# A change to a kernel

A Trainium2 kernel in raw Bass. Each change is traced through the code before it is run; then its result is given, and at the end why.

## The inputs

From the reference program:

~~~python
D_MODEL = 1024
BATCH = 1
SEQ = 512
DEPTH = 2
GRID_W = 64
CTX_LEN = 256
HEAD_DIM = 64
BRANCH_WIDTH = D_MODEL // 2
N_BRANCH = 4
NA_HEADS = BRANCH_WIDTH // HEAD_DIM
NA_KR = 8
NA_KC = 16
SW_HEADS = BRANCH_WIDTH // HEAD_DIM
SW_KV_HEADS = 2
SW_WINDOW = 128
SW_BLOCK = 128
GLA_HEADS = 4
GLA_DK = BRANCH_WIDTH // 2
GLA_DV = BRANCH_WIDTH
GLA_RANK = 16
GLA_TAU = 16.0
GLA_CHUNK = 64
HY_WIDTH = BRANCH_WIDTH
HY_CONV = 3
HY_EMB = 33
HY_FFN = 64
HY_TARGET = 1e-2
HY_FAST_PCT = 0.3
HY_SLOW_PCT = 1.5
ROPE_BASE = 10000.0
EPS = 1e-6
NEG_INF = -1e30
F32 = jnp.float32
IN_WIDTHS = (
    BRANCH_WIDTH, BRANCH_WIDTH, BRANCH_WIDTH, BRANCH_WIDTH,
    BRANCH_WIDTH, SW_KV_HEADS * HEAD_DIM, SW_KV_HEADS * HEAD_DIM, BRANCH_WIDTH,
    GLA_DK, GLA_DK, GLA_DV, GLA_RANK, GLA_RANK, BRANCH_WIDTH,
    3 * HY_WIDTH, BRANCH_WIDTH,
    N_BRANCH * D_MODEL,
)
IN_TOTAL = sum(IN_WIDTHS)
kernel_name = "hybrid_dit_parallel_mixers"
_drawn_inputs = setup_inputs
def setup_inputs(seed: int = 0) -> dict:
    key = jax.random.key(seed)
    ks = jax.random.split(key, 28)
    nrm = lambda k, shape, scale: jax.random.normal(k, shape, jnp.float32) * scale
    d = D_MODEL
    return {
        "x": nrm(ks[0], (BATCH, SEQ, d), 1.0),
        "c": nrm(ks[1], (BATCH, d), 1.0),
        "ctx": nrm(ks[2], (BATCH, CTX_LEN, d), 1.0),
        "c_ctx": nrm(ks[3], (d,), 1.0),
        "norm_w": 1.0 + nrm(ks[4], (DEPTH, d), 0.02),
        "w_mod": nrm(ks[5], (DEPTH, d, 3 * d), d ** -0.5),
        "b_mod": nrm(ks[6], (DEPTH, 3 * d), 0.01),
        "w_in": nrm(ks[7], (DEPTH, d, IN_TOTAL), d ** -0.5),
        "rpb": nrm(ks[8], (DEPTH, NA_HEADS, 2 * NA_KR - 1, 2 * NA_KC - 1), 0.5),
        "sink": nrm(ks[9], (DEPTH, SW_HEADS), 0.5),
        "w_alpha_up": nrm(ks[10], (DEPTH, 2, GLA_RANK, GLA_DK), GLA_RANK ** -0.5),
        "b_alpha": nrm(ks[11], (DEPTH, 2, GLA_DK), 0.1),
        "gla_norm_w": 1.0 + nrm(ks[12], (DEPTH, GLA_DV // GLA_HEADS), 0.02),
        "conv_w": nrm(ks[13], (DEPTH, HY_CONV, 3 * HY_WIDTH), HY_CONV ** -0.5),
        "conv_b": nrm(ks[14], (DEPTH, 3 * HY_WIDTH), 0.01),
        "filt_w1": nrm(ks[15], (DEPTH, HY_EMB, HY_FFN), HY_EMB ** -0.5),
        "filt_b1": nrm(ks[16], (DEPTH, HY_FFN), 0.1),
        "filt_w2": nrm(ks[17], (DEPTH, HY_FFN, HY_FFN), HY_FFN ** -0.5),
        "filt_b2": nrm(ks[18], (DEPTH, HY_FFN), 0.1),
        "filt_w3": nrm(ks[19], (DEPTH, HY_FFN, HY_FFN), HY_FFN ** -0.5),
        "filt_b3": nrm(ks[20], (DEPTH, HY_FFN), 0.1),
        "filt_freq": 1.0 + nrm(ks[21], (DEPTH, HY_FFN), 0.02),
        "filt_wout": nrm(ks[22], (DEPTH, HY_FFN, 2 * HY_WIDTH), HY_FFN ** -0.5),
        "filt_bias": nrm(ks[23], (DEPTH, HY_WIDTH), 0.5),
        "w_branch": nrm(ks[24], (DEPTH, N_BRANCH, BRANCH_WIDTH, d), BRANCH_WIDTH ** -0.5),
        "w_out": nrm(ks[25], (DEPTH, d, d), d ** -0.5),
        "final_norm_w": 1.0 + nrm(ks[26], (d,), 0.02),
    }
def setup_inputs(seed=0):
    import zlib
    import numpy as np
    out = dict(_drawn_inputs(seed))
    spreads = {}
    factors = {'b_mod': 2.842,
     'sink': 8.0,
     'b_alpha': 2.767,
     'gla_norm_w': 7.987,
     'conv_b': 22.799,
     'filt_freq': 8.0,
     'final_norm_w': 8.388,
     'rpb': 5.449}
    for name, (base, spread) in spreads.items():
        noise = np.random.default_rng([zlib.crc32(name.encode()), seed]).standard_normal(out[name].shape)
        drawn = base * np.exp(spread * noise) if base else spread * noise
        out[name] = __import__('jax').numpy.asarray(drawn.astype(out[name].dtype))
    for name, factor in factors.items():
        out[name] = (out[name] * factor).astype(out[name].dtype)
    return out
~~~

## The kernel

This version passes the check below. Parts that the changes do not touch are left out, as marked.

~~~python
import math
from contextlib import ExitStack
import numpy as np
import concourse.bass as bass
from concourse import mybir
F32 = mybir.dt.float32
F32R = mybir.dt.float32r
BF16 = mybir.dt.bfloat16
I32 = mybir.dt.int32
ALU = mybir.AluOpType
ACT = mybir.ActivationFunctionType
AX = mybir.AxisListType.X
D_MODEL, SEQ, CTX, DEPTH = 1024, 512, 256, 2
T = SEQ + CTX
KT = D_MODEL // 128
# ... lines 16 to 19 left out
EPS = 1e-6
# ... lines 21 to 30 left out
TILES = {
    "D": [("u", i, UH + 128 * i, False) for i in range(12)] + [("gd", i, GH + 128 * i, False) for i in range(4)],
    "C": [("lr", 0, LRF, True)] + [("kg", i, KG + 128 * i, True) for i in range(2)]
         + [("qg", i, QG + 128 * i, False) for i in range(2)] + [("vg", i, VG + 128 * i, True) for i in range(4)]
         + [("gg", i, GG + 128 * i, False) for i in range(4)],
    "A": [("ka", i, KA + 128 * i, True) for i in range(4)] + [("va", i, VA + 128 * i, True) for i in range(4)]
# ... lines 37 to 40 left out
MIXERS = ("D", "C", "A", "B")
BRANCH = {"A": 0, "B": 1, "C": 2, "D": 3}
# ... lines 43 to 60 stand in the diff
        order += [("proj", L, "out", m) for m in range(KT)]
    return order
ORDER = tile_order()
POS = {key: n for n, key in enumerate(ORDER)}
SPLITS = [key for key in ORDER if key[0] in ("proj", "gate")]
# ... lines 66 to 71 left out
X_AT = 13312
# ... lines 73 to 82 stand in the diff
FHF, FHB, FDEC = ZSPEC, ZSPEC + 2048, HV
# ... lines 84 to 92 stand in the diff
          bias, rope, rot, alpha_w, masks_f, masks_b, masks_u, x_mid, v_mid, out):
    with ExitStack() as ctx:
        def sb(name, shape, dt=F32):
            return ctx.enter_context(nc.sbuf_tensor(name, shape, dt))
        def sem(name):
            return ctx.enter_context(nc.semaphore(name))
        ar = sb("arena", [128, ARENA])
# ... lines 100 to 105 left out
        ones, ident = const_f[:, 0:128], const_f[:, 128:256]
        ident_b = sb("ident_b", [128, 128], BF16)
        bmask = sb("bmask", [128, 2, 128], BF16)
        cmask = sb("cmask", [128, 2, T], BF16)
        umask = sb("umask", [128, 2, 128], I32)
        alt = const_f[:, 256:257]
        rotm = sb("rotm", [128, 128])
        aw = sb("aw", [32, 512])
# ... lines 114 to 119 stand in the diff
        gend = sb("gend", [128, 2, 12])
        pf = ctx.enter_context(nc.psum_tensor("psum", [128, 8 * 512], F32))
        def at(off, *shape):
            n = int(np.prod(shape))
            v = ar[:, off:off + n]
            if len(shape) == 1:
                return v
            names = "abcd"[:len(shape)]
            return v.rearrange(f"p ({' '.join(names)}) -> p {' '.join(names)}",
                               **{k: s for k, s in zip(names, shape)})
        y = {b: at(Y_AT[b], 4, T) for b in MIXERS}
        slot_tile = ring[:, :, :].rearrange("p s (k m) -> p s k m", k=KT)
        slot_br = ring[:, :, :].rearrange("p s (b k m) -> p s b k m", b=2, k=4)
        ring_full = [sem(f"ring_full{s}") for s in range(SLOTS)]
        ring_read = [sem(f"ring_read{s}") for s in range(SLOTS)]
# ... lines 135 to 137 left out
        first_in = sem("first_in")
# ... lines 139 to 144 stand in the diff
        h_ready = sem("h_ready")
        v_tr = sem("v_tr")
        v_done = sem("v_done")
# ... lines 148 to 150 left out
        aw_in = sem("aw_in")
        x_in = sem("x_in")
        x_saved = sem("x_saved")
        tile_ready = sem("tile_ready")
        drained = [sem("drained0"), sem("drained1")]
        conv_ready = sem("conv_ready")
        dve_chain = sem("dve_chain")
# ... lines 158 to 163 left out
        norm_ps = sem("norm_ps")
        norm_ms = sem("norm_ms")
# ... lines 166 to 174 left out
        hy_out = sem("hy_out")
        gl_alpha = sem("gl_alpha")
        gl_z = sem("gl_z")
        gl_ln = sem("gl_ln")
# ... lines 179 to 184 stand in the diff
        gl_kv = sem("gl_kv")
        gl_state = sem("gl_state")
        gl_qk = sem("gl_qk")
        gl_at = sem("gl_at")
        gl_atc = sem("gl_atc")
# ... lines 190 to 195 stand in the diff
        vblk_in = sem("vblk_in")
# ... lines 197 to 220 left out
        def slot(key):
            return POS[key] % SLOTS
        def turns(key):
            return POS[key] // SLOTS + 1
        def wait_used(eng, key):
            if key[0] == "gate":
                eng.wait_ge(mg_unit, MG(key[1]) + 4 * key[2] + key[3] + 1)
            else:
                eng.wait_ge(tile_ready, tile_no[key[1:]] + 1)
        def next_split(key, ahead=2):
            n = SPLIT_NO[key] + ahead
# ... lines 232 to 238 stand in the diff
            return (t % 2) * 1024
        def wait_tile(eng, L, name, i):
            t = tile_no[L, name, i]
            eng.wait_ge(drained[t % 2], t // 2 + 1)
# ... lines 243 to 269 left out
        for L in range(DEPTH):
# ... lines 271 to 275 left out
        hy_runs = [(0, False), (0, True), (1, False)]
# ... lines 277 to 381 left out
        def _(pe):
# ... lines 383 to 396 stand in the diff
                return pe.matmul(out, w_lo[:, w, k, :], h_hi[:, k, src], start=False, stop=last)
            def transpose_values(L, mixer, what, i):
                n = value_no(L, what, i)
                wait_tile(pe, L, what, i)
                if n:
                    pe.wait_ge(v_done, n)
                v = at(VT_AT[mixer] + T * (n % 2), T)
                for tt in range(6):
# ... lines 405 to 411 stand in the diff
                    key = ("proj", L, what, i)
                    t = tile_no[L, what, i]
                    pe.wait_ge(ring_read[slot(key)], turns(key))
                    if t >= 2:
                        pe.wait_ge(drained[t % 2], t // 2)
                    for c0, c1 in ((0, SEQ), (SEQ, width(L, need))):
                        if c1 == c0:
                            continue
                        for k in range(KT):
                            if n == 0 and mixer == "D" and c0 == 0:
                                pe.wait_ge(h_ready, 2 * KT * L + k + 1)
                            mm = split_product(pf[:, pair(t) + c0:pair(t) + c1], SPLIT_NO[key] % 2, slice(c0, c1), k,
# ... lines 424 to 441 stand in the diff
                h3, wo = at(FH0, 512)[0:64, :], at(FWO, 1024)[0:64, :]
                if step < 3:
# ... lines 444 to 490 left out
            def hyena(run):
# ... lines 492 to 521 left out
                for cc in range(4):
                    if cc >= 2:
                        pe.wait_ge(hy_out, 4 * run + cc - 1)
                    for j in range(2 * nt):
# ... lines 526 to 558 stand in the diff
                        base = 2048 if d == 0 else 0
# ... lines 560 to 568 left out
                    for e in range(2):
                        rows = slice(64 * e, 64 * e + 64)
                        for d in range(2):
                            pe.wait_ge(gl_state, 2 * N + e + 1)
                            pe.wait_ge(gl_qk, 2 * N + d + 1)
                            base = (2048 if e == 0 else 0) + 1024 * d
                            for tt in range(nto):
                                mm = pe.matmul(pf[:, base + 128 * tt:base + 128 * tt + 128],
                                               E[rows, d, 1, 128 * tt:128 * tt + 128], E[rows, d, 0, 128 * tt:128 * tt + 128],
                                               start=True, stop=True)
# ... lines 579 to 585 stand in the diff
                        for tt in range(nto):
                            o = pf[:, base + 128 * tt:base + 128 * tt + 128]
                            pe.matmul(o, v[:, tt, vc], A[:, e, 0, 128 * tt:128 * tt + 128], start=True, stop=False)
                            pe.matmul(o, v[:, tt, vc], A[:, e, 1, 128 * tt:128 * tt + 128], start=False, stop=False)
                            for p in range(2):
                                for d in range(2):
                                    mm = pe.matmul(o[:, 64 * p:64 * p + 64], S[rows, d, state_slot(d, 2 * tt + p), :],
# ... lines 593 to 606 stand in the diff
# ... lines 607 to 751 left out
            for step in range(filter_steps(4)):
                filter_step(HYN[False], 0, step)
                mod_tile(*MOD_AT["start"][step], "start")
            barrier(pe, PH(0, "filter"))
# ... lines 756 to 761 stand in the diff
# ... lines 762 to 780 left out
        def _(act):
# ... lines 782 to 791 left out
            def drain(L, mixer):
                for n, (what, i, _, need) in enumerate(TILES[mixer]):
# ... lines 794 to 820 left out
                    else:
                        off = {"ka": AK, "qb": BQ, "kb": BK, "qg": GQ, "kg": GK}[what]
                        drain_tile(L, what, i, need, at(off + T * i, T)[:, 0:w], ACT.Copy,
# ... lines 824 to 829 stand in the diff
                if step < 3:
                    act.wait_ge(filt_dve, bd + step + 1)
# ... lines 832 to 852 left out
            def hyena(run):
# ... lines 854 to 862 left out
                for j in range(2 * c["nt"]):
# ... lines 864 to 901 stand in the diff
                u0 = unit0[L, mixer]
                p_at = AP_ if A else BTMP
# ... lines 904 to 967 left out
            for L in range(DEPTH):
# ... lines 969 to 974 left out
                barrier(act, PH(L, "D"))
                if L < DEPTH - 1:
                    for step in range(filter_steps(2)):
                        filter_step(HYN[True], 1, step)
                    hyena(2 * L + 1)
# ... lines 980 to 986 stand in the diff
                attention(L, "B")
                merge(L)
            for k in range(KT):
                wait_tile(act, DEPTH - 1, "out", k)
                act.activation(at(NSQ, KT, T)[:, k, 0:SEQ], at(X_AT, KT, T)[:, k, 0:SEQ], ACT.Square).then_inc(fin_sq, 1)
            act.wait_ge(norm_ms, DEPTH + 1)
            act.activation(at(MGATE, SEQ), at(MGATE, SEQ), ACT.Sqrt).then_inc(norm_rt, 1)
        @block.vector
        def _(dve):
            chain = [0]
            def link(ins):
                chain[0] += 1
                ins.then_inc(dve_chain, 1)
                dve.wait_ge(dve_chain, chain[0])
            def filter_step(c, run, step):
# ... lines 1002 to 1035 left out
                else:
# ... lines 1037 to 1045 left out
                    if j == 2 * nt - 1:
                        dve.wait_ge(filt_pe, bp + 3 + 6 * nt + 1)
                        dve.wait_ge(filt_dve, FD(run) + 3 + 4 * nt + 3)
                        dve.tensor_tensor(ks[0:1, nt, :], pf[0:1, 2048:2560], rl[0:1, :], ALU.mult).then_inc(filt_dve, 1)
            def low_part(n):
                key = SPLITS[n]
# ... lines 1052 to 1099 stand in the diff
                dst = (at(HX0, 4, T), at(HZ, 4, T), at(HV, 4, T))[i // 4][:, i % 4, :]
                src = pf[:, pair(t):pair(t) + T]
                dve.wait_ge(conv_ready, 12 * L + i + 1)
                for c0, c1 in segs:
                    ins = dve.scalar_tensor_tensor(dst[:, c0 + 1:c1], src[:, c0:c1 - 1], par[:, P_CW + i:P_CW + i + 1],
# ... lines 1105 to 1110 left out
            def project(L, mixer):
# ... lines 1112 to 1119 left out
                for j, (what, i, _, _) in enumerate(tiles):
# ... lines 1121 to 1123 left out
                    if what == "gd":
# ... lines 1125 to 1129 left out
                        dve.tensor_tensor(z, z, at(HV, 4, T)[:, i, 0:w], ALU.mult).then_inc(hy_z, 1)
                    if j >= 2 and tiles[j - 2][0] in VALUES:
# ... lines 1132 to 1137 stand in the diff
                        add_bias(0, 2 * KT, MOD_TILES)
            def hyena(run):
# ... lines 1140 to 1161 left out
                for cc in range(4):
                    dve.wait_ge(hy_inv, 4 * run + cc + 1)
                    zz, xx, yy = z[:, cc, c0:c0 + n], x0[:, cc, c0:c0 + n], y["D"][:, cc, c0:c0 + n]
                    dve.scalar_tensor_tensor(zz, zz, par[:, P_FB + cc:P_FB + cc + 1],
                                             pf[:, 512 * (4 + cc % 2):512 * (4 + cc % 2) + n], ALU.mult, ALU.add)\
                        .then_inc(hy_out, 1)
# ... lines 1168 to 1211 stand in the diff
                        for s in range(11):
                            n = chunk_at(d, s)
                            kv = pf[:, base + 1024 * (n % 2) + 128 * (n // 2):base + 1024 * (n % 2) + 128 * (n // 2) + 128]
                            ins = dve.scalar_tensor_tensor(S[:, d, s + 1, :], S[:, d, s, :], gend[:, d, n:n + 1], kv,
# ... lines 1216 to 1219 left out
                    for e in range(2):
                        for d in range(2):
                            dve.wait_ge(gl_at, 4 * N + 2 * e + d + 1)
                            base = (2048 if e == 0 else 0) + 1024 * d
# ... lines 1224 to 1241 stand in the diff
                dve.wait_ge(rope_in, 16 * (L + 1))
# ... lines 1243 to 1321 left out
            def merge(L):
# ... lines 1323 to 1350 left out
                for m in range(KT):
# ... lines 1352 to 1355 left out
                    for c, (c0, c1) in enumerate(((0, SEQ), (SEQ, w))):
                        if c1 > c0:
                            ins = dve.scalar_tensor_tensor(x[:, m, c0:c1], pf[:, pair(t) + c0:pair(t) + c1],
# ... lines 1359 to 1361 left out
                dve.memset(rmx[:, 2 + i:3 + i], 0.0).then_inc(mg_prod, 1)
# ... lines 1363 to 1368 stand in the diff
                    dve.wait_ge(par_in, 16 * L)
# ... lines 1370 to 1397 left out
    def tile(w, c0, n=128):
# ... lines 1399 to 1402 left out
    def weights(kind, L, a, b=None):
# ... lines 1404 to 1412 left out
        c0 = start[a, b]
# ... lines 1414 to 1432 left out
    for col, name in ((P_FREQ, "filt_freq"), (P_B1, "filt_b1"), (P_B2, "filt_b2"), (P_B3, "filt_b3")):
# ... lines 1434 to 1442 left out
    for j, c0 in enumerate(NATTEN_COL0):
        col, kcol = NKC * j + c, c0 + ck
        first = np.clip(col - NKC // 2, 0, GRID_W - NKC)
# ... lines 1446 to 1486 left out
    tt = np.arange(T)
# ... lines 1488 to 1533 left out
~~~

## The check

Each version is built for the chip and then run in the instruction-level simulator with its race detector on. The run must end, and the outputs must be finite and agree with the reference within bounds. A version can fail by a data race, a semaphore race, a deadlock, NaN or inf, wrong values, a read of memory that it has not written, or a refusal by the build. The simulator fills memory that was never written with NaN and refuses most reads of bytes that still belong to an earlier tile.

## Change 1, to the kernel above

~~~diff
--- before.py
+++ after.py
@@ -43,18 +43,24 @@
 MOD_TILES = 3 * KT
 BRANCH_TILES = 6
 MOD_AT = {"start": [(0, m) for m in range(2 * KT)],
-          "D": [(0, m) for m in range(2 * KT, MOD_TILES)] + [(1, m) for m in range(8)],
+          "norm": [(0, m) for m in range(2 * KT, 2 * KT + 5)],
+          "D": [(0, m) for m in range(2 * KT + 5, MOD_TILES)] + [(1, m) for m in range(8)],
           "C": [(1, m) for m in range(8, 21)],
           "A": [(1, m) for m in range(21, MOD_TILES)]}
+MOD_PLACES = ("start", "norm", "D", "C", "A")
+MOD_NO = {lm: n for n, lm in enumerate(lm for p in MOD_PLACES for lm in MOD_AT[p])}
+def riders(L, place, i):
+    if L or place not in MOD_AT:
+        return []
+    first = 2 if place == "A" else 0
+    return MOD_AT[place][i - first:i - first + 1] if i >= first else []
 def tile_order():
-    order = [("mod",) + lm for lm in MOD_AT["start"]]
+    order = [("mod",) + lm for lm in MOD_AT["start"] + MOD_AT["norm"]]
     for L in range(DEPTH):
         for b in MIXERS:
-            extra = MOD_AT.get(b, []) if L == 0 else []
             for i, ti in enumerate(TILES[b]):
                 order.append(("proj", L) + ti[:2])
-                if i < len(extra):
-                    order.append(("mod",) + extra[i])
+                order += [("mod",) + lm for lm in riders(L, b, i)]
         for m in range(KT):
             order += [("gate", L, m, 0), ("gate", L, m, 1), ("branch", L, m, 0),
                       ("gate", L, m, 2), ("gate", L, m, 3), ("branch", L, m, 1)]
@@ -73,10 +79,10 @@
 HX0, HZ, HV = 13312, 16384, 19456
 ZSPEC, HTMP = 22528, 26624
 LR, GQ, GK, GV, GE, GS, GL, GAT = 6144, 6912, 8448, 9984, 13056, 17664, 20736, 23808
-GR, GO = GL + 1536, (GL + 2304, 26880)
+GSQ, GO = (LR, GQ), (GK, 26880)
 AQ, AK, AV, AVB, ABIAS, AP_, APT, AO = 9216, 12288, 15360, (15360, 16384, 18432, 19456), 20480, 24576, 25856, 27136
 BQ, BK, BV, BROPE, BTMP = 12288, 15360, 16128, 16896, 17920
-VT_AT = {"C": GL, "A": AP_, "B": BTMP + 3072}
+VT_AT = {"C": GAT, "A": AP_, "B": BTMP + 3072}
 NSQ, NRS = 19456, 25600
 MACC, MGATE, MPROD = 19456, 25600, (12288, 27136)
 FZE, FH0, FH1, FT, FABS = KSPEC, KSPEC + 512, KSPEC + 1024, KSPEC + 1536, KSPEC + 2048
@@ -84,9 +90,10 @@
 FW, FWO = KSPEC + 3072, HTMP
 P_NORM, P_BMOD, P_CW, P_CB, P_FB, P_BA, P_GN, P_FREQ, P_B1, P_B2, P_B3, P_SINK, P_FIN, P_C, P_W = (
     0, 8, 32, 68, 80, 84, 88, 89, 90, 91, 92, 93, 101, 109, 125)
-MOD_COL = {"start": 3 * 512, "D": 7 * 512, "C": 7 * 512, "A": 7 * 512}
+MOD_COL = {"start": 3 * 512, "norm": 2 * 512, "D": 7 * 512, "C": 7 * 512, "A": 7 * 512}
 NORM_COL = 4 * 512
 VALUES = ("va", "vb", "vg")
+ALPHA_AT = {2: (0, 0), 3: (0, 1), 10: (1, 0), 11: (1, 1)}
 def gate_place(v):
     return BRANCH_TILES * (v // 4) + (0, 1, 3, 4)[v % 4]
 def build(nc, wstream, xT, params, zembT, filt_w, filt_wout, decay, dft, dft_c, idft, idft_c,
@@ -114,6 +121,7 @@
         par = sb("par", [128, P_W])
         csil = sb("csil", [128, 8, 2])
         mod = sb("mod", [128, DEPTH, MOD_TILES, 2])
+        mod_row = sb("mod_row", [2, 2, 128])
         nscale = sb("nscale", [128, 8, 2])
         stat = sb("stat", [128, 2, 4, 8])
         rmx = sb("rmx", [128, 4])
@@ -139,6 +147,8 @@
         par_first = sem("par_first")
         par_in = sem("par_in")
         csil_ready = sem("csil_ready")
+        row_done = sem("row_done")
+        mod_tr = sem("mod_tr")
         mod_done = sem("mod_done")
         norm_t = sem("norm_t")
         h_high = sem("h_high")
@@ -179,6 +189,7 @@
         gl_cum = sem("gl_cum")
         gl_rest = sem("gl_rest")
         gl_exp = sem("gl_exp")
+        gl_exp2 = sem("gl_exp2")
         gl_ke = sem("gl_ke")
         gl_tr = sem("gl_tr")
         gl_ket = sem("gl_ket")
@@ -190,6 +201,7 @@
         gl_o = sem("gl_o")
         gl_sq = sem("gl_sq")
         gl_ss = sem("gl_ss")
+        gl_rd = sem("gl_rd")
         gl_ms = sem("gl_ms")
         gl_rt = sem("gl_rt")
         gl_fin = sem("gl_fin")
@@ -232,7 +244,6 @@
             return n if n < len(SPLITS) else None
         def value_no(L, what, i):
             return 9 * L + {"vg": 0, "va": 4, "vb": 8}[what] + i
-        mod_places = [p for p in ("start",) + MIXERS if p in MOD_AT]
         def width(L, needed):
             return T if L < DEPTH - 1 or needed else SEQ
         def pair(t):
@@ -383,14 +394,22 @@
             def mod_tile(L, m, place):
                 key = ("mod", L, m)
                 j = MOD_AT[place].index((L, m))
-                if j == 0 and place != "start":
-                    pe.wait_ge(mod_done, mod_places.index(place))
+                if j == 0 and MOD_PLACES.index(place) >= 2:
+                    pe.wait_ge(mod_done, MOD_PLACES.index(place))
+                if j:
+                    mod_column(place, j - 1)
                 pe.wait_ge(ring_full[slot(key)], 16 * turns(key))
-                col = MOD_COL[place] + 2 * j
+                col = MOD_COL[place]
                 for k in range(KT):
-                    mm = pe.matmul(pf[:, col:col + 2], slot_tile[:, slot(key), k, :], csil[:, k, :],
+                    mm = pe.matmul(pf[0:2, col:col + 128], csil[:, k, :], slot_tile[:, slot(key), k, :],
                                    start=(k == 0), stop=(k == KT - 1))
                 mm.then_inc(ring_read[slot(key)], 1)
+                if j == len(MOD_AT[place]) - 1:
+                    mod_column(place, j)
+            def mod_column(place, j):
+                pe.wait_ge(row_done, MOD_NO[MOD_AT[place][j]] + 1)
+                col = MOD_COL[place] + 128 + 2 * j
+                pe.matmul(pf[:, col:col + 2], mod_row[:, j % 2, :], ident[0:2, 0:2], start=True, stop=True).then_inc(mod_tr, 1)
             def split_product(out, w, src, k, first, last):
                 pe.matmul(out, w_hi[:, w, k, :], h_hi[:, k, src], start=first, stop=False)
                 pe.matmul(out, w_hi[:, w, k, :], h_lo[:, k, src], start=False, stop=False)
@@ -405,7 +424,6 @@
                     mm = pe.transpose(pf[:, 2048 + 128 * tt:2048 + 128 * tt + 128], v[:, 128 * tt:128 * tt + 128], ident[:, :])
                 mm.then_inc(v_tr, 1)
             def project(L, mixer, tiles):
-                extra = MOD_AT.get(mixer, []) if L == 0 else []
                 turned = None
                 for n in tiles:
                     what, i, _, need = TILES[mixer][n]
@@ -424,18 +442,23 @@
                                                k == 0, k == KT - 1)
                     mm.then_inc(tile_ready, 1)
                     if mixer == "A" and n == 0:
-                        pe.wait_ge(gl_ms, 4 * (L + 1))
+                        gla_squares(L, 1)
+                    if mixer == "A" and n == 1:
+                        pe.wait_ge(gl_rd, 4 * (L + 1))
                     if turned:
                         transpose_values(L, mixer, *turned)
                     turned = (what, i) if what in VALUES else None
+                    if mixer == "C" and n in ALPHA_AT:
+                        gla_alpha(L, *ALPHA_AT[n])
                     if mixer == "C" and n < 2:
                         continue
-                    for lm in extra[0:3] if (mixer, n) == ("C", 2) else extra[n:n + 1]:
-                        mod_tile(*lm, mixer)
+                    for i in range(3) if (mixer, n) == ("C", 2) else (n,):
+                        for lm in riders(L, mixer, i):
+                            mod_tile(*lm, mixer)
                     if (L, mixer) == (1, "D"):
                         filter_step(HYN[False], 2, n)
-                if extra and n == len(TILES[mixer]) - 1:
-                    pe.wait_ge(mod_done, mod_places.index(mixer) + 1)
+                if L == 0 and mixer in MOD_AT and n == len(TILES[mixer]) - 1:
+                    pe.wait_ge(mod_done, MOD_PLACES.index(mixer) + 1)
             def filter_step(c, run, step):
                 nt, n = c["nt"], c["n"]
                 base_d, base_a = FD(run), FA(run)
@@ -526,33 +549,53 @@
                         mm = pe.matmul(pf[:, 512 * (4 + cc % 2):512 * (4 + cc % 2) + n], zs[:, j, 128 * cc:128 * cc + 128],
                                        inv[:, j, :], start=(j == 0), stop=(j == 2 * nt - 1))
                     mm.then_inc(hy_inv, 1)
+            def gla_alpha(L, hp, d):
+                N = 2 * L + hp
+                lr = at(LR, T)
+                if (hp, d) == (0, 0):
+                    wait_tile(pe, L, "lr", 0)
+                    pe.wait_ge(aw_in, 16 * (L + 1))
+                    pe.wait_ge(hy_out, 4 * len([r for r in hy_runs if r[0] <= L]))
+                elif d == 0:
+                    pe.wait_ge(v_done, value_no(L, "vg", 3) + 1)
+                else:
+                    pe.wait_ge(gl_z, 2 * N + 1)
+                c0 = 128 * (2 * d + hp)
+                pe.matmul(pf[:, 2048:2048 + SEQ], aw[:, c0:c0 + 128], lr[0:32, 0:SEQ], start=True, stop=True)
+                pe.matmul(pf[:, 2048 + SEQ:2048 + T], aw[:, c0:c0 + 128], lr[0:32, SEQ:T],
+                          start=True, stop=True).then_inc(gl_alpha, 1)
+            def gla_turn(L, hp):
+                N = 2 * L + hp
+                for d in range(2):
+                    pe.wait_ge(gl_ke, 2 * N + d + 1)
+                    for tt in range(6):
+                        mm = pe.transpose(pf[:, 1024 * d + 128 * tt:1024 * d + 128 * tt + 128],
+                                          at(GE, 2, 3, T)[:, d, 2, 128 * tt:128 * tt + 128], ident[:, :])
+                    mm.then_inc(gl_tr, 1)
+            def gla_squares(L, hp):
+                N, oc = 2 * L + hp, width(L, False)
+                for e in range(2):
+                    base = 2048 + 1024 * e
+                    pe.wait_ge(gl_sq, 2 * N + e + 1)
+                    for c0, c1 in ((0, SEQ), (SEQ, oc)):
+                        if c1 > c0:
+                            mm = pe.matmul(pf[:, base + c0:base + c1], ones[:, :], at(GSQ[e], T)[:, c0:c1], start=True, stop=True)
+                    mm.then_inc(gl_ss, 1)
             def gla(L):
                 oc = width(L, False)
                 nto = oc // 128
-                q, k, v = at(GQ, 2, T), at(GK, 2, T), at(GV, 6, 512)
-                lr = at(LR, T)
+                v = at(GV, 6, 512)
                 E = at(GE, 2, 3, T)
                 S = at(GS, 2, 12, 128)
                 A = at(GAT, 2, 2, T)
                 wait_tile(pe, L, "gg", 3)
                 wait_tile(pe, L, "gg", 2)
-                pe.wait_ge(v_done, value_no(L, "vg", 3) + 1)
-                pe.wait_ge(aw_in, 16 * (L + 1))
+                pe.wait_ge(gl_z, 4 * L + 4)
+                gla_turn(L, 0)
                 for hp in range(2):
                     N = 2 * L + hp
-                    if N:
-                        pe.wait_ge(gl_fin, 2 * N)
-                    for d in range(2):
-                        c0 = 128 * (2 * d + hp)
-                        pe.matmul(pf[:, 1024 * d:1024 * d + SEQ], aw[:, c0:c0 + 128], lr[0:32, 0:SEQ], start=True, stop=True)
-                        pe.matmul(pf[:, 1024 * d + SEQ:1024 * d + T], aw[:, c0:c0 + 128], lr[0:32, SEQ:T],
-                                  start=True, stop=True).then_inc(gl_alpha, 1)
-                    for d in range(2):
-                        pe.wait_ge(gl_ke, 2 * N + d + 1)
-                        for tt in range(6):
-                            mm = pe.transpose(pf[:, 1024 * d + 128 * tt:1024 * d + 128 * tt + 128],
-                                              E[:, d, 2, 128 * tt:128 * tt + 128], ident[:, :])
-                        mm.then_inc(gl_tr, 1)
+                    if hp:
+                        pe.wait_ge(gl_rd, 2 * N)
                     pe.wait_ge(gl_ket, 2 * N + 2)
                     for d in range(2):
                         ket = E[:, d, 2, :].rearrange("p (t f) -> p t f", t=6)
@@ -579,7 +622,7 @@
                             mm.then_inc(gl_at, 1)
                     for e in range(2):
                         rows = slice(64 * e, 64 * e + 64)
-                        base = 2048 if e == 0 else 0
+                        base = 2048 + 1024 * e
                         vc = slice(128 * (2 * hp + e), 128 * (2 * hp + e) + 128)
                         pe.wait_ge(gl_atc, 4 * N + 2 * e + 2)
                         pe.wait_ge(gl_state, 2 * N + 2)
@@ -593,14 +636,9 @@
                                                    E[rows, d, 0, 128 * tt + 64 * p:128 * tt + 64 * p + 64],
                                                    start=False, stop=(p == 1 and d == 1))
                         mm.then_inc(gl_o, 1)
-                    for e in range(2):
-                        base = 3072 if e == 0 else 2048
-                        pe.wait_ge(gl_sq, 2 * N + e + 1)
-                        sq = at(GL, 2, T)[:, e, :]
-                        for c0, c1 in ((0, SEQ), (SEQ, oc)):
-                            if c1 > c0:
-                                mm = pe.matmul(pf[:, base + c0:base + c1], ones[:, :], sq[:, c0:c1], start=True, stop=True)
-                        mm.then_inc(gl_ss, 1)
+                    if hp == 0:
+                        gla_squares(L, 0)
+                        gla_turn(L, 1)
             def rotary(L):
                 for i in range(5):
                     wait_tile(pe, L, *(("qb", i) if i < 4 else ("kb", 0)))
@@ -756,6 +794,8 @@
             for L in range(DEPTH):
                 norm(L)
                 if L == 0:
+                    for lm in MOD_AT["norm"]:
+                        mod_tile(*lm, "norm")
                     pe.wait_ge(mask_in, 16 * 5)
                 project(L, "D", range(16))
                 hyena(2 * L)
@@ -824,6 +864,13 @@
                                    scale=HD ** -0.5 if what[0] == "q" else 1.0)
                     if (L, mixer) == (1, "D"):
                         filter_step(HYN[False], 2, n)
+                    if mixer == "C" and n in (4, 12):
+                        gla_log(L, n // 12)
+                    if mixer == "C" and n in (6, 7):
+                        gla_decay(L, 0, n - 6)
+                        gla_decay_rest(L, 0, n - 6)
+                    if mixer == "A" and n in (1, 2):
+                        gla_root(L, 1, n - 1)
             def filter_step(c, run, step):
                 nt, n = c["nt"], c["n"]
                 bd = FD(run)
@@ -864,38 +911,53 @@
                     act.wait_ge(hy_spec, HZS(run) + j + 1)
                     act.activation(at(ZSPEC, 8, 512)[:, j, :], pf[:, 512 * (6 + j % 2):512 * (7 + j % 2)], ACT.Copy)\
                         .then_inc(hy_zs, 1)
+            def gla_log(L, hp):
+                N = 2 * L + hp
+                zb = [at(GL + 1536 * d, T) for d in range(2)]
+                lb = [at(GL + 1536 * d + T, T) for d in range(2)]
+                for d in range(2):
+                    act.wait_ge(gl_z, 2 * N + d + 1)
+                    act.activation(lb[d], zb[d], ACT.Abs).then_inc(gl_ln, 1)
+                for d in range(2):
+                    act.wait_ge(gl_ln, 6 * N + d + 1)
+                    act.activation(lb[d], lb[d], ACT.Exp, scale=-1.0).then_inc(gl_ln, 1)
+                for d in range(2):
+                    act.wait_ge(gl_ln, 6 * N + d + 3)
+                    act.activation(lb[d], lb[d], ACT.Ln, bias=1.0).then_inc(gl_ln, 1)
+            def gla_decay(L, hp, d):
+                E, lb = at(GE, 2, 3, T), at(GL + 1536 * d + T, T)
+                act.wait_ge(gl_cum, 4 * L + 2 * hp + d + 1)
+                act.activation(E[:, d, 0, :], lb, ACT.Exp, scale=1.0 / 16)
+                act.activation(E[:, d, 1, :], lb, ACT.Exp, scale=-1.0 / 16).then_inc(gl_exp, 1)
+            def gla_decay_rest(L, hp, d):
+                act.wait_ge(gl_rest, 4 * L + 2 * hp + d + 1)
+                act.activation(at(GE, 2, 3, T)[:, d, 2, :], at(GL + 1536 * d, T), ACT.Exp, scale=1.0 / 16).then_inc(gl_exp2, 1)
+            def gla_root(L, hp, e):
+                act.wait_ge(gl_ms, 4 * L + 2 * hp + e + 1)
+                r = at(GSQ[e], T)[:, 0:width(L, False)]
+                act.activation(r, r, ACT.Sqrt).then_inc(gl_rt, 1)
             def gla(L):
                 oc = width(L, False)
-                E = at(GE, 2, 3, T)
                 for hp in range(2):
                     N = 2 * L + hp
                     for d in range(2):
-                        zb, lb = at(GL + 1536 * d, T), at(GL + 1536 * d + T, T)
-                        act.wait_ge(gl_z, 2 * N + d + 1)
-                        act.activation(lb, zb, ACT.Abs).then_inc(gl_ln, 1)
-                        act.wait_ge(gl_ln, 6 * N + 3 * d + 1)
-                        act.activation(lb, lb, ACT.Exp, scale=-1.0).then_inc(gl_ln, 1)
-                        act.wait_ge(gl_ln, 6 * N + 3 * d + 2)
-                        act.activation(lb, lb, ACT.Ln, bias=1.0).then_inc(gl_ln, 1)
-                    for d in range(2):
-                        zb, lb = at(GL + 1536 * d, T), at(GL + 1536 * d + T, T)
-                        act.wait_ge(gl_cum, 2 * N + d + 1)
-                        act.activation(E[:, d, 0, :], lb, ACT.Exp, scale=1.0 / 16)
-                        act.activation(E[:, d, 1, :], lb, ACT.Exp, scale=-1.0 / 16)
-                        act.wait_ge(gl_rest, 2 * N + d + 1)
-                        act.activation(E[:, d, 2, :], zb, ACT.Exp, scale=1.0 / 16).then_inc(gl_exp, 1)
-                    for d in range(2):
                         act.wait_ge(gl_tr, 2 * N + d + 1)
-                        act.activation(E[:, d, 2, :], pf[:, 1024 * d:1024 * d + T], ACT.Copy).then_inc(gl_ket, 1)
+                        act.activation(at(GE, 2, 3, T)[:, d, 2, :], pf[:, 1024 * d:1024 * d + T], ACT.Copy).then_inc(gl_ket, 1)
+                    if hp == 0:
+                        act.wait_ge(gl_kv, 2 * N + 2)
+                        gla_decay_rest(L, 1, 0)
+                        gla_decay_rest(L, 1, 1)
+                    else:
+                        gla_decay(L, 1, 0)
+                        gla_decay(L, 1, 1)
+                        gla_root(L, 0, 0)
+                        gla_root(L, 0, 1)
+                        act.wait_ge(gl_fin, 2 * N)
                     for e in range(2):
-                        base = 2048 if e == 0 else 0
+                        base = 2048 + 1024 * e
                         act.wait_ge(gl_o, 2 * N + e + 1)
                         act.activation(at(GO[e], T)[:, 0:oc], pf[:, base:base + oc], ACT.Copy)
-                        act.activation(at(GL, 2, T)[:, e, 0:oc], pf[:, base:base + oc], ACT.Square).then_inc(gl_sq, 1)
-                    for e in range(2):
-                        act.wait_ge(gl_ms, 2 * N + e + 1)
-                        r = at(GR, T)[:, 0:oc]
-                        act.activation(r, r, ACT.Sqrt).then_inc(gl_rt, 1)
+                        act.activation(at(GSQ[e], T)[:, 0:oc], pf[:, base:base + oc], ACT.Square).then_inc(gl_sq, 1)
             def attention(L, mixer):
                 A = mixer == "A"
                 us = units(mixer, L)
@@ -980,7 +1042,6 @@
                     barrier(act, PH(L, "Dc"))
                 drain(L, "C")
                 gla(L)
-                act.wait_ge(gl_fin, 4 * (L + 1))
                 drain(L, "A")
                 attention(L, "A")
                 drain(L, "B")
@@ -1052,48 +1113,65 @@
                 dve.wait_ge(split_hi, n + 1)
                 dve.tensor_tensor(w_lo[:, n % 2], slot_tile[:, slot(key)], w_hi[:, n % 2].bitcast(F32), ALU.subtract)\
                     .then_inc(ring_read[slot(key)], 1)
+            def mod_products(L, m):
+                key, n = ("mod", L, m), MOD_NO[L, m]
+                place = [p for p in MOD_PLACES if (L, m) in MOD_AT[p]][0]
+                j = MOD_AT[place].index((L, m))
+                dve.wait_ge(ring_read[slot(key)], turns(key))
+                if n:
+                    dve.wait_ge(mod_tr, max(1, n - 1))
+                col = MOD_COL[place]
+                dve.tensor_copy(mod_row[:, j % 2, :], pf[0:2, col:col + 128]).then_inc(row_done, 1)
             def modulation(place):
-                key = ("mod",) + MOD_AT[place][-1]
-                dve.wait_ge(ring_read[slot(key)], turns(key))
+                dve.wait_ge(mod_tr, MOD_NO[MOD_AT[place][-1]] + 1)
                 for L in range(DEPTH):
                     ms = [m for l, m in MOD_AT[place] if l == L]
                     if ms:
-                        c0 = MOD_COL[place] + 2 * MOD_AT[place].index((L, ms[0]))
+                        c0 = MOD_COL[place] + 128 + 2 * MOD_AT[place].index((L, ms[0]))
                         ins = dve.tensor_copy(mod[:, L, ms[0]:ms[-1] + 1, :],
                                               pf[:, c0:c0 + 2 * len(ms)].rearrange("p (m c) -> p m c", c=2))
                 ins.then_inc(mod_done, 1)
-                dve.wait_ge(mod_done, mod_places.index(place) + 1)
+                dve.wait_ge(mod_done, MOD_PLACES.index(place) + 1)
             def add_bias(L, m0, m1):
                 for c in range(2):
                     link(dve.tensor_tensor(mod[:, L, m0:m1, c], mod[:, L, m0:m1, c], par[:, P_BMOD + m0:P_BMOD + m1], ALU.add))
             def norm(L, x):
                 rstd = at(NRS, T)
-                dve.wait_ge(norm_ps, L + 1)
-                link(dve.tensor_scalar(rstd, pf[:, NORM_COL:NORM_COL + T], 1.0 / D_MODEL, EPS, ALU.mult, ALU.add))
-                dve.reciprocal(rstd, rstd).then_inc(norm_ms, 1)
                 if L == 0:
                     modulation("start")
                 add_bias(L, 0, 2 * KT if L == 0 else MOD_TILES)
                 for c in range(2):
                     link(dve.scalar_tensor_tensor(nscale[:, :, c], mod[:, L, KT:2 * KT, c], 1.0, par[:, P_NORM:P_NORM + KT],
                                                   ALU.add, ALU.mult))
+                dve.wait_ge(norm_ps, L + 1)
+                link(dve.tensor_scalar(rstd, pf[:, NORM_COL:NORM_COL + T], 1.0 / D_MODEL, EPS, ALU.mult, ALU.add))
+                dve.reciprocal(rstd, rstd).then_inc(norm_ms, 1)
+                if L == 0:
+                    mod_products(*MOD_AT["norm"][0])
+                else:
+                    dve.wait_ge(x_saved, 16 * KT * L)
                 dve.wait_ge(norm_rt, L + 1)
-                if L:
-                    dve.wait_ge(x_saved, 16 * KT * L)
-                for k in range(KT):
+                def scaled(k):
                     for c, (c0, c1) in enumerate(((0, SEQ), (SEQ, T))):
                         ins = dve.scalar_tensor_tensor(x[:, k, c0:c1], x[:, k, c0:c1], nscale[:, k, c:c + 1], rstd[:, c0:c1],
                                                        ALU.mult, ALU.mult)
                     ins.then_inc(norm_t, 1)
+                scaled(0)
+                scaled(1)
                 for k in range(KT):
                     dve.wait_ge(h_high, 2 * KT * L + k + 1)
                     for c, (c0, c1) in enumerate(((0, SEQ), (SEQ, T))):
                         ins = dve.scalar_tensor_tensor(h_lo[:, k, c0:c1], x[:, k, c0:c1], mod[:, L, k, c:c + 1],
                                                        h_hi[:, k, c0:c1].bitcast(F32), ALU.add, ALU.subtract)
                     ins.then_inc(h_ready, 1)
+                    if k + 2 < KT:
+                        scaled(k + 2)
+                    if L == 0 and k % 2 == 0:
+                        mod_products(*MOD_AT["norm"][k // 2 + 1])
                 if L == 0:
                     low_part(0)
                     low_part(1)
+                    modulation("norm")
             def conv(L, i):
                 segs = ((0, SEQ), (SEQ, T))[:2 if L < DEPTH - 1 else 1]
                 t = tile_no[L, "u", i]
@@ -1132,6 +1210,25 @@
                         values(*tiles[j - 2][:2])
                     if (L, mixer) == (1, "D"):
                         filter_step(HYN[False], 2, j)
+                    if mixer == "C":
+                        if j in ALPHA_AT:
+                            gla_z(L, *ALPHA_AT[j])
+                        if j in (4, 5):
+                            gla_cum(L, 0, j - 4)
+                        if j in (8, 9):
+                            gla_rest_keys(L, 0, j - 8)
+                            gla_queries(L, 0, j - 8)
+                    if mixer == "A" and j < 4:
+                        if j == 0:
+                            gla_mean(L, 1, 0)
+                            gla_mean(L, 1, 1)
+                        else:
+                            (gla_inverse if j < 3 else gla_finish)(L, 1, (j - 1) % 2)
+                            if j == 3:
+                                gla_finish(L, 1, 1)
+                    for r in (() if mixer == "C" and j < 2 else range(3) if (mixer, j) == ("C", 2) else (j,)):
+                        for lm in riders(L, mixer, r):
+                            mod_products(*lm)
                 if L == 0 and mixer in MOD_AT:
                     modulation(mixer)
                     if mixer == "D":
@@ -1168,44 +1265,67 @@
                     dve.wait_ge(hy_out, 4 * run + cc + 1)
                     link(dve.tensor_tensor(yy, yy, xx, ALU.mult))
                     link(dve.tensor_tensor(yy, yy, zz, ALU.mult))
+            def gla_z(L, hp, d):
+                dve.wait_ge(gl_alpha, 4 * L + 2 * hp + d + 1)
+                dve.tensor_scalar(at(GL + 1536 * d, T), pf[:, 2048:2048 + T],
+                                  par[:, P_BA + 2 * d + hp:P_BA + 2 * d + hp + 1], None, ALU.add).then_inc(gl_z, 1)
+            def gla_cum(L, hp, d):
+                N = 2 * L + hp
+                zb, lb = at(GL + 1536 * d, T), at(GL + 1536 * d + T, T)
+                dve.wait_ge(gl_ln, 6 * N + d + 5)
+                link(dve.scalar_tensor_tensor(zb, zb, 0.0, lb, ALU.min, ALU.subtract))
+                if d == 0:
+                    dve.tensor_tensor_scan(lb, cmask[:, 0, :], zb, 0.0, ALU.mult, ALU.add).then_inc(gl_cum, 1)
+                else:
+                    dve.tensor_tensor_scan(lb[:, ::-1], cmask[:, 1, ::-1], zb[:, ::-1], 0.0, ALU.mult, ALU.add)\
+                        .then_inc(gl_cum, 1)
+                dve.wait_ge(gl_cum, 2 * N + d + 1)
+                l3 = lb.rearrange("p (n c) -> p n c", c=64)
+                end = l3[:, :, 63:64] if d == 0 else l3[:, :, 0:1]
+                dve.tensor_tensor(zb.rearrange("p (n c) -> p n c", c=64), end.to_broadcast([128, 12, 64]), l3,
+                                  ALU.subtract).then_inc(gl_rest, 1)
+            def gla_rest_keys(L, hp, d):
+                e2 = at(GE, 2, 3, T)[:, d, 2, :]
+                dve.wait_ge(gl_exp2, 4 * L + 2 * hp + d + 1)
+                dve.tensor_tensor(e2, e2, at(GK, 2, T)[:, hp, :], ALU.mult).then_inc(gl_ke, 1)
+            def gla_queries(L, hp, d):
+                oc = width(L, False)
+                E = at(GE, 2, 3, T)
+                dve.wait_ge(gl_exp, 4 * L + 2 * hp + d + 1)
+                e3 = E[:, d, 0, :].rearrange("p (n c) -> p n c", c=64)
+                dve.tensor_tensor(E[:, d, 1, :], E[:, d, 1, :], at(GK, 2, T)[:, hp, :], ALU.mult)
+                link(dve.tensor_copy(gend[:, d, :], e3[:, :, 63 if d == 0 else 0]))
+                dve.tensor_tensor(E[:, d, 0, 0:oc], E[:, d, 0, 0:oc], at(GQ, 2, T)[:, hp, 0:oc], ALU.mult).then_inc(gl_qk, 1)
+            def gla_mean(L, hp, e):
+                oc, base = width(L, False), 2048 + 1024 * e
+                dve.wait_ge(gl_ss, 4 * L + 2 * hp + e + 1)
+                dve.tensor_scalar(at(GSQ[e], T)[:, 0:oc], pf[:, base:base + oc], 1.0 / 128, EPS, ALU.mult, ALU.add)\
+                    .then_inc(gl_rd, 1)
+            def gla_inverse(L, hp, e):
+                r = at(GSQ[e], T)[:, 0:width(L, False)]
+                dve.wait_ge(gl_rd, 4 * L + 2 * hp + e + 1)
+                dve.reciprocal(r, r).then_inc(gl_ms, 1)
+            def gla_finish(L, hp, e):
+                oc, n = width(L, False), 4 * L + 2 * hp + e + 1
+                r, o, yy = at(GSQ[e], T)[:, 0:oc], at(GO[e], T)[:, 0:oc], y["C"][:, 2 * hp + e, 0:oc]
+                dve.wait_ge(gl_rt, n)
+                link(dve.scalar_tensor_tensor(o, o, par[:, P_GN:P_GN + 1], r, ALU.mult, ALU.mult))
+                dve.tensor_tensor(yy, yy, o, ALU.mult).then_inc(gl_fin, 1)
             def gla(L):
                 oc = width(L, False)
-                q, k = at(GQ, 2, T), at(GK, 2, T)
-                E = at(GE, 2, 3, T)
                 S = at(GS, 2, 12, 128)
                 A = at(GAT, 2, 2, T)
-                link(dve.memset(A, 0.0))
+                dve.memset(A, 0.0)
                 link(dve.memset(S[:, :, 0, :], 0.0))
+                gla_cum(L, 1, 0)
+                gla_cum(L, 1, 1)
                 wait_tile(dve, L, "gg", 3)
                 wait_tile(dve, L, "gg", 2)
                 for hp in range(2):
                     N = 2 * L + hp
-                    for d in range(2):
-                        zb, lb = at(GL + 1536 * d, T), at(GL + 1536 * d + T, T)
-                        dve.wait_ge(gl_alpha, 2 * N + d + 1)
-                        dve.tensor_scalar(zb, pf[:, 1024 * d:1024 * d + T], par[:, P_BA + 2 * d + hp:P_BA + 2 * d + hp + 1], None,
-                                          ALU.add).then_inc(gl_z, 1)
-                    for d in range(2):
-                        zb, lb = at(GL + 1536 * d, T), at(GL + 1536 * d + T, T)
-                        dve.wait_ge(gl_ln, 6 * N + 3 * d + 3)
-                        link(dve.scalar_tensor_tensor(zb, zb, 0.0, lb, ALU.min, ALU.subtract))
-                        if d == 0:
-                            dve.tensor_tensor_scan(lb, cmask[:, 0, :], zb, 0.0, ALU.mult, ALU.add).then_inc(gl_cum, 1)
-                        else:
-                            dve.tensor_tensor_scan(lb[:, ::-1], cmask[:, 1, ::-1], zb[:, ::-1], 0.0, ALU.mult, ALU.add)\
-                                .then_inc(gl_cum, 1)
-                        dve.wait_ge(gl_cum, 2 * N + d + 1)
-                        l3 = lb.rearrange("p (n c) -> p n c", c=64)
-                        end = l3[:, :, 63:64] if d == 0 else l3[:, :, 0:1]
-                        dve.tensor_tensor(zb.rearrange("p (n c) -> p n c", c=64), end.to_broadcast([128, 12, 64]), l3,
-                                          ALU.subtract).then_inc(gl_rest, 1)
-                    for d in range(2):
-                        dve.wait_ge(gl_exp, 2 * N + d + 1)
-                        e3 = E[:, d, 0, :].rearrange("p (n c) -> p n c", c=64)
-                        dve.tensor_tensor(E[:, d, 2, :], E[:, d, 2, :], k[:, hp, :], ALU.mult).then_inc(gl_ke, 1)
-                        dve.tensor_tensor(E[:, d, 1, :], E[:, d, 1, :], k[:, hp, :], ALU.mult)
-                        link(dve.tensor_copy(gend[:, d, :], e3[:, :, 63 if d == 0 else 0]))
-                        dve.tensor_tensor(E[:, d, 0, 0:oc], E[:, d, 0, 0:oc], q[:, hp, 0:oc], ALU.mult).then_inc(gl_qk, 1)
+                    if hp:
+                        gla_queries(L, 1, 0)
+                        gla_queries(L, 1, 1)
                     for d in range(2):
                         dve.wait_ge(gl_kv, 2 * N + d + 1)
                         base = 2048 if d == 0 else 0
@@ -1224,18 +1344,16 @@
                             dve.copy_predicated(A[:, e, d, 0:oc].rearrange("p (t i) -> p t i", i=128),
                                                 umask[:, d:d + 1, :].to_broadcast([128, oc // 128, 128]),
                                                 pf[:, base:base + oc].rearrange("p (t i) -> p t i", i=128)).then_inc(gl_atc, 1)
-                    for e in range(2):
-                        base = 3072 if e == 0 else 2048
-                        r = at(GR, T)[:, 0:oc]
-                        o = at(GO[e], T)[:, 0:oc]
-                        yy = y["C"][:, 2 * hp + e, 0:oc]
-                        dve.wait_ge(gl_ss, 2 * N + e + 1)
-                        link(dve.tensor_scalar(r, pf[:, base:base + oc], 1.0 / 128, EPS, ALU.mult, ALU.add))
-                        dve.reciprocal(r, r).then_inc(gl_ms, 1)
-                        dve.wait_ge(gl_rt, 2 * N + e + 1)
-                        link(dve.scalar_tensor_tensor(o, o, par[:, P_GN:P_GN + 1], r, ALU.mult, ALU.mult))
-                        dve.tensor_tensor(yy, yy, o, ALU.mult).then_inc(gl_fin, 1)
-                        dve.wait_ge(gl_fin, 2 * N + e + 1)
+                    if hp == 0:
+                        for d in range(2):
+                            gla_rest_keys(L, 1, d)
+                        for e in range(2):
+                            gla_mean(L, 0, e)
+                    else:
+                        for e in range(2):
+                            gla_inverse(L, 0, e)
+                        for e in range(2):
+                            gla_finish(L, 0, e)
             def rotary(L):
                 cs = at(BROPE, 2, 512)
                 t = at(BTMP, 512)
@@ -1363,6 +1481,7 @@
             dve.wait_ge(par_first, 16)
             for step in range(filter_steps(4)):
                 filter_step(HYN[False], 0, step)
+                mod_products(*MOD_AT["start"][step])
             barrier(dve, PH(0, "filter"))
             for L in range(DEPTH):
                 if L:
~~~

### Trace

1. Hunks in order.
- `MOD_AT` gains "norm" (5 tiles), so "D" becomes 3+8. `MOD_PLACES`, `MOD_NO` and `riders` are new, and the stream order follows them.
- `GR` goes. `GSQ=(LR,GQ)`, `GO=(GK,26880)`, `VT_AT["C"]=GAT`.
- `MOD_COL["norm"]` is bank 2. `ALPHA_AT` is new.
- New `mod_row` tile. New semaphores `row_done`, `mod_tr`, `gl_exp2`, `gl_rd`.
- PE: modulation is computed as a row [2,128], then turned by `mod_column`. The gated linear attention is cut into `gla_alpha`, `gla_turn`, `gla_squares`, partly spread over projects C and A.
- ACT: `gla_log`, `gla_decay`, `gla_decay_rest`, `gla_root`. The final `gl_fin` wait goes.
- DVE: `mod_products`, reordered `norm`, split gla pieces.

2. Operands of the row product. Stationary `csil[:, k, :]` is [128,2], moving is [128,128], output is `pf[0:2, col:col+128]`: legal. The column product has stationary `mod_row` [2,128], moving `ident[0:2,0:2]`, output [128,2] at col+128+2j. For j=15 this ends at col+160, inside the bank. Each group is complete before the next `start`, so cleared bits lose no sum. `mod_row` costs 1 KiB per partition.

3. Can PE overwrite the row before DVE copies it? Tile j first runs `mod_column(place, j-1)`, which waits `row_done >= MOD_NO+1`. That is 1 for tile 1 and 15 for start tile 15. DVE waits `ring_read`, carried by the last row matmul. The last tile of a place turns itself at once. No overlap in the bank.

4. Can DVE overwrite a `mod_row` half still being read? Tile n waits `mod_tr >= n-1`, which covers n-2, the same half inside a place. At a place change parity breaks: norm ends n=20, j=4, half 0; D starts n=21, j=0, half 0, and waits only 20. However `modulation("norm")` ran earlier on DVE with `mod_tr` 21. D to C (31 to 32) and C to A (44 to 45) are held the same way by their own `modulation`.

5. Bank 2 for "norm" against project tile t=1, whose pair is 1024. DVE runs `low_part(1)` before `modulation("norm")`, so `ring_read` does not protect the read. Between PE tile 0 and tile 1 comes `mod_tile` for D j=0, with place index 2, which waits `mod_done` 2. That is the norm copy's increment, so bank 2 is released first.

6. Norm order. DVE does norm product 0, waits `norm_rt`, scales 0 and 1, then per k waits `h_high`, writes `h_lo`, scales k+2, with products 1 to 4 at k=0,2,4,6. Five products match five tiles. PE issues them straight after its sums; each needs only the former row. Eight chunks are scaled: 0, 1, then 2 to 7. ACT's norm loop is left out; its `h_high` counts are per chunk. `x_saved` is still waited before any scaling for L=1. Bias and scale moved ahead of `norm_ps` depend only on `mod` and `par`.

7. Alpha in banks 4 and 5. PE n=2 waits `lr`, `aw_in`, and `hy_out` 8 (L=0) or 12 (L=1). At n=3 it waits `gl_z` 2N+1. The value transpose of vg0 at n=6 also writes 2048, and for L=0 has no `v_done` wait. What orders DVE's read of alpha (0,1)? `wait_tile` vg0 needs ACT's drain of tile 5, which follows `gla_log` after tile 4, and that waits `gl_z` 2. Closed through ACT. At n=10 it waits `v_done` 4; DVE runs `values` for tile 8 ahead of `gla_z` in j=10. At n=11 it waits `gl_z` 3.

8. Log chain. ACT increments run Abs 1,2, Exp 3,4, Ln 5,6. Waits d+1, d+3 and DVE's d+5 name the right ones; for N=3 they are 18 higher. ACT n=6 waits `gl_cum` 1 from DVE j=4, and n=7 waits 2 from j=5. DVE j=8,9 wait `gl_exp2` and `gl_exp` 1,2. No piece waits on a later one of its waiter.

9. `gla_z(1,0)` rewrites zb at j=10. ACT's last read of zb, `decay_rest(0,d)`, was awaited at j=8,9. ACT's own reads of lb were awaited by DVE at j=8,9 (`gl_exp`), ahead of the `gl_z` 3 that `gla_log(1)` waits for before it rewrites lb, and `gl_cum`/`gl_rest` reads on DVE precede `gl_z` 3. The order stands.

10. Space reuse. VT at GAT is 23808 on; `memset(A)` follows DVE's `values` of vg3, which needs the transposes. `GO[0]` is k of hp 0 and `GSQ[1]` is q of hp 0, both last read by `gla_queries(0)`; `gl_o` comes after `gl_qk`. `GSQ[0]` is lr, last read by alpha hp 1, before PE's `gl_o`. k of hp 1 at 9216 is untouched. `GO[1]` starts exactly where GAT ends, 26880.

11. gla banks. Turn 0 uses banks 0-3 after gg2, gg3 are drained. kv follows `gl_ket`. Bank 7 is free, since project C ends on `mod_done` 4. o now uses 2048+1024e: e=0 after `gl_atc` 2, e=1 after 4, so all masked copies are finished. Squares reuse o's banks after `gl_sq`. `gla_turn(L,1)` writes banks 0-3 after `gl_atc` 4. hp 1 kv writes 2048 after `gl_rd` 2N (2, or 6 for L=1).

12. Deadlock question in hp 1. ACT runs ket, decay(1), then `gla_root(L,0,0)` waiting `gl_ms`, which DVE gives only at the end of its hp 1. DVE needs `gl_exp` (ACT, before root), `gl_kv` and `gl_at` (PE). PE needs `gl_rd` 2N (DVE, end of its hp 0), ket, state, qk and atc, no later ACT work. So DVE gets to `gla_inverse`, ACT roots, DVE finishes, ACT passes `gl_fin` 2N and copies o. In hp 0 `decay_rest(1)` waits `gl_rest` from `gla_cum(1)`, issued early in DVE's gla. Its write of E2 follows `gl_kv`, and decay(1)'s write of E0 follows hp 0's `gl_o`.

13. Tail in A. PE n=0 squares, DVE j=0 means, PE n=1 waits `gl_rd` 4, then A's mod tiles (n=2 to 4) may use bank 7. DVE inverts at j=1,2; ACT roots at n=1,2; DVE finishes both at j=3. ACT's early ka drains write 12288 up, over GV, GE and GS, read by PE before `gl_o`, which ACT has passed. In the arena, finish reads only GSQ, GO and y; va scratch at 24576 to 26112 misses 26880.

14. The ring. At C, DVE's look-ahead low part of qg1 may sit before products of C tiles 0-2, while PE's C tile 1 needs the row of tile 0. With positions lr p, mods p+1, p+3, p+5, qg1 at p+8, a ring of 5 or fewer could stall if low part precedes; `SLOTS` and that line are left out, so this cannot be decided. Likewise the PE wait for the load of `ident`, now used in the start phase, lies in unseen lines.

15. Weighing. Every printed count and reuse closes. Riskiest new access is norm's bank 2 against tile t=1, closed by `pe.wait_ge(mod_done, MOD_PLACES.index(place))`. What remains is the unseen ring depth, then the `ident` load. The forecast is a pass.

Verdict before the run: it passes the check (chance of passing: 76 in 100).

### Result

The version passed the check.

## Why change 1 passed

A near version failed with a data race:

~~~text
RaceCondition: Single-core race (core 0)
WRITE(arena) without proper synchronization with prior op READ(arena) which is DVE instruction #295, but this WRITE is only synchronized with DVE instructions through #292.
Prior Instruction I-13252 : DVE TensorScalarPtr wait:S[dve_chain]>=90 out=[dt.float32@arena_set+21504:[[27904, 128], [1, 768]]] in=[dt.bfloat16@cmask_set:[[1536, 128], [1, 768]], 0, dt.float32@arena_set+20736:[[27904, 128], [1, 768]]] op0=AluOpType.mult reverse0=False op1=AluOpType.add reverse1=False apply_transpose=False is_tensor_scalar_addr=False is_scalar_tensor_tensor=True is_tensor_tensor_scan=True negate_second_output=False  update:S[gl_cum]++1
[cut]
~~~

From that version to this one:

~~~diff
--- before.py
+++ after.py
@@ -83,5 +83,5 @@
 AQ, AK, AV, AVB, ABIAS, AP_, APT, AO = 9216, 12288, 15360, (15360, 16384, 18432, 19456), 20480, 24576, 25856, 27136
 BQ, BK, BV, BROPE, BTMP = 12288, 15360, 16128, 16896, 17920
-VT_AT = {"C": GL, "A": AP_, "B": BTMP + 3072}
+VT_AT = {"C": GAT, "A": AP_, "B": BTMP + 3072}
 NSQ, NRS = 19456, 25600
 MACC, MGATE, MPROD = 19456, 25600, (12288, 27136)
~~~

The easiest place to break was the vg scratch. Before the change, `VT_AT["C"]` could be `GL`, because PE issued the alpha products only after `pe.wait_ge(v_done, value_no(L, "vg", 3) + 1)`; by then the scratch was no longer needed. Now `gla_z`, `gla_log` and `gla_cum` for hp 0 run inside project C, while the vg tiles pass through the scratch. `GL` holds zb and lb from 20736 to 23808. `"C": GAT` puts both value halves at 23808 to 25344, outside it. GAT's own first use, `dve.memset(A, 0.0)`, comes after DVE's `values`.

The near version kept `"C": GL`. Its message names the scan of `gla_cum(…, 0)`, DVE #295, reading 20736 and writing 21504, and a WRITE ordered only through #292. The message does not print the writer. It is likely ACT's drain of vg0, whose even half would be 20736. ACT drains tile 5 after `gla_log` at tile 4, and first waits for `gl_cum` only after tile 6. Nothing orders that write behind the scan, and zb would be overwritten too. The rule comes from the code and the message: an engine may reuse bytes that another engine reads only after a wait that covers their last reader.

On a chip. No chip run of this version is shown, and a pass in the simulator leaves that open.

The trace in hindsight. The forecast was right. Steps 7 to 10 carried it, yet no step set the vg scratch against the live zb and lb. Step 10 took VT at GAT as given and checked only the later `memset(A)`, so the risk the near version shows was closed only in part. Step 13 is false in "over GV, GE and GS": ka drains cover 12288 to 15360, while GS starts at 17664. Its conclusion stands, as PE's reads of GV and GE precede `gl_o`. Step 14 rested on the left-out `SLOTS`, the low-part line and the `ident` load; the pass settles both doubts for the simulator. Step 6 left ACT's norm loop unseen.

To carry over. When a phase is moved earlier to overlap another, list the scratch ranges live in both and check that each shared range is either disjoint or guarded by a wait on its last reader; a wait removed with the old order may have been the only guard.
